# ScalarE ordering at the start of the S5 input phase: waits on the unit-save semaphores before the lag-ordered copies of u into uf

A Trainium2 kernel in raw Bass, reviewed for correctness before it was run.

## The reference

~~~python
import math
import jax, jax.numpy as jnp
from jax import lax
import numpy as np
D_MODEL = 2048
BATCH = 1
SEQ = 256
DEPTH = 2
CHUNK = 64
N_MIXERS = 2
N_GDN_LAYERS = (DEPTH + 1) // 2
N_S5_LAYERS = DEPTH // 2
GDN_K_HEADS = 16
GDN_V_HEADS = 32
GDN_HEAD_K = 128
GDN_HEAD_V = 128
GDN_CONV = 4
GDN_KEY_DIM = GDN_K_HEADS * GDN_HEAD_K
GDN_VAL_DIM = GDN_V_HEADS * GDN_HEAD_V
GDN_CONV_DIM = 2 * GDN_KEY_DIM + GDN_VAL_DIM
GDN_PROJ_DIM = GDN_CONV_DIM + GDN_VAL_DIM + 2 * GDN_V_HEADS
S5_GROUP_CH = 16
S5_GROUPS = D_MODEL // S5_GROUP_CH
S5_STATE = 64
FF_DIM = 4 * D_MODEL
PLE_DIM = 256
NORM_EPS = 1e-6
L2_EPS = 1e-6
kernel_name = 'hybrid_gdn_s5_stream_encoder'
def rms_norm(x, g):
    xf = x.astype(jnp.float32)
    y = xf * lax.rsqrt(jnp.mean(xf * xf, axis=-1, keepdims=True) + NORM_EPS)
    return (y * g.astype(jnp.float32)).astype(x.dtype)
def l2_normalize(x):
    xf = x.astype(jnp.float32)
    return xf * lax.rsqrt(jnp.sum(xf * xf, axis=-1, keepdims=True) + L2_EPS)
def causal_depthwise_conv(x, w):
    k, c = w.shape
    return lax.conv_general_dilated(
        x, w[:, None, :].astype(x.dtype), window_strides=(1,), padding=[(k - 1, 0)],
        dimension_numbers=('NWC', 'WIO', 'NWC'), feature_group_count=c)
def gated_delta_rule_chunked(q, k, v, g, beta):
    bsz, seq, nh, dk = q.shape
    dv = v.shape[-1]
    nc = seq // CHUNK
    def to_chunks(t):
        return t.reshape(bsz, nc, CHUNK, nh, -1).transpose(0, 3, 1, 2, 4)
    q, k, v = to_chunks(q), to_chunks(k), to_chunks(v)
    g = to_chunks(g[..., None])[..., 0]
    beta = to_chunks(beta[..., None])[..., 0]
    gc = jnp.cumsum(g, axis=-1)
    idx = jnp.arange(CHUNK)
    causal = idx[:, None] >= idx[None, :]
    strict = idx[:, None] > idx[None, :]
    decay = jnp.where(causal, jnp.exp(jnp.minimum(gc[..., :, None] - gc[..., None, :], 0.0)), 0.0)
    kb = k * beta[..., None]
    m = jnp.where(strict, jnp.einsum('bhnid,bhnjd->bhnij', kb, k) * decay, 0.0)
    eye = jnp.eye(CHUNK, dtype=m.dtype)
    t_inv = lax.linalg.triangular_solve(eye + m, jnp.broadcast_to(eye, m.shape),
                                        left_side=True, lower=True, unit_diagonal=True)
    u = jnp.einsum('bhnij,bhnjd->bhnid', t_inv, v * beta[..., None])
    w = jnp.einsum('bhnij,bhnjd->bhnid', t_inv, kb * jnp.exp(gc)[..., None])
    qk = jnp.where(causal, jnp.einsum('bhnid,bhnjd->bhnij', q, k) * decay, 0.0)
    g_last = gc[..., -1]
    qg = q * jnp.exp(gc)[..., None]
    kd = k * jnp.exp(g_last[..., None] - gc)[..., None]
    def step(state, xs):
        qg_n, kd_n, w_n, u_n, qk_n, gl_n = xs
        v_new = u_n - jnp.einsum('bhck,bhkv->bhcv', w_n, state)
        o_n = (jnp.einsum('bhck,bhkv->bhcv', qg_n, state)
               + jnp.einsum('bhij,bhjv->bhiv', qk_n, v_new))
        state = state * jnp.exp(gl_n)[..., None, None] + jnp.einsum('bhck,bhcv->bhkv', kd_n, v_new)
        return state, o_n
    s0 = jnp.zeros((bsz, nh, dk, dv), jnp.float32)
    xs = tuple(jnp.moveaxis(t, 2, 0) for t in (qg, kd, w, u, qk, g_last))
    _, o = lax.scan(step, s0, xs)
    return o.transpose(1, 0, 3, 2, 4).reshape(bsz, seq, nh, dv)
def gdn_mixer(hn, w_in, conv_w, a_log, dt_bias, o_norm, w_out):
    bsz, seq, _ = hn.shape
    proj = hn @ w_in
    qkv = proj[..., :GDN_CONV_DIM]
    z = proj[..., GDN_CONV_DIM:GDN_CONV_DIM + GDN_VAL_DIM]
    b = proj[..., GDN_CONV_DIM + GDN_VAL_DIM:GDN_CONV_DIM + GDN_VAL_DIM + GDN_V_HEADS]
    a = proj[..., GDN_CONV_DIM + GDN_VAL_DIM + GDN_V_HEADS:]
    qkv = jax.nn.silu(causal_depthwise_conv(qkv, conv_w))
    q = qkv[..., :GDN_KEY_DIM].reshape(bsz, seq, GDN_K_HEADS, GDN_HEAD_K)
    k = qkv[..., GDN_KEY_DIM:2 * GDN_KEY_DIM].reshape(bsz, seq, GDN_K_HEADS, GDN_HEAD_K)
    v = qkv[..., 2 * GDN_KEY_DIM:].reshape(bsz, seq, GDN_V_HEADS, GDN_HEAD_V).astype(jnp.float32)
    rep = GDN_V_HEADS // GDN_K_HEADS
    q = jnp.repeat(l2_normalize(q), rep, axis=2) * (GDN_HEAD_K ** -0.5)
    k = jnp.repeat(l2_normalize(k), rep, axis=2)
    beta = jax.nn.sigmoid(b.astype(jnp.float32))
    g = -jnp.exp(a_log.astype(jnp.float32)) * jax.nn.softplus(a.astype(jnp.float32) + dt_bias.astype(jnp.float32))
    o = gated_delta_rule_chunked(q, k, v, g, beta)
    o = rms_norm(o, o_norm) * jax.nn.silu(z.reshape(bsz, seq, GDN_V_HEADS, GDN_HEAD_V).astype(jnp.float32))
    return o.reshape(bsz, seq, GDN_VAL_DIM).astype(hn.dtype) @ w_out
def s5_mixer(hn, w_in, lam_re, lam_im, log_step, b_re, b_im, c_re, c_im, d_skip, w_out):
    bsz, seq, _ = hn.shape
    u = (hn @ w_in).astype(jnp.float32)
    ug = u.reshape(bsz, seq, S5_GROUPS, S5_GROUP_CH).astype(jnp.complex64)
    lam = lax.complex(lam_re.astype(jnp.float32), lam_im.astype(jnp.float32))
    step = jnp.exp(log_step.astype(jnp.float32))[:, None]
    lam_bar = jnp.exp(lam * step)
    b_bar = lax.complex(b_re.astype(jnp.float32), b_im.astype(jnp.float32)) * ((lam_bar - 1.0) / lam)[..., None]
    bu = jnp.einsum('bsgc,gpc->bsgp', ug, b_bar)
    a = jnp.broadcast_to(lam_bar, bu.shape)
    def combine(left, right):
        a1, x1 = left
        a2, x2 = right
        return a1 * a2, a2 * x1 + x2
    _, states = lax.associative_scan(combine, (a, bu), axis=1)
    c = lax.complex(c_re.astype(jnp.float32), c_im.astype(jnp.float32))
    y = jnp.einsum('bsgp,gcp->bsgc', states, c).real.reshape(bsz, seq, D_MODEL)
    y = y + d_skip.astype(jnp.float32) * u
    h = jax.nn.gelu(y).astype(hn.dtype)
    vg = h @ w_out
    return vg[..., :D_MODEL] * jax.nn.sigmoid(vg[..., D_MODEL:])
def squared_relu_mlp(hn, w_up, w_down):
    return jnp.square(jax.nn.relu(hn @ w_up)) @ w_down
def setup_inputs(seed: int = 0) -> dict:
    key = jax.random.key(seed)
    ks = iter(jax.random.split(key, 40))
    def normal(shape, scale):
        return jax.random.normal(next(ks), shape, jnp.float32) * scale
    def gain(shape):
        return 1.0 + normal(shape, 0.02)
    x = normal((BATCH, SEQ, D_MODEL), 1.0)
    p = normal((DEPTH, BATCH, SEQ, PLE_DIM), 1.0)
    norm_mix = gain((DEPTH, D_MODEL))
    norm_mlp = gain((DEPTH, D_MODEL))
    norm_ple = gain((DEPTH, D_MODEL))
    norm_final = gain((D_MODEL,))
    gdn_w_in = normal((N_GDN_LAYERS, D_MODEL, GDN_PROJ_DIM), D_MODEL ** -0.5)
    gdn_conv_w = normal((N_GDN_LAYERS, GDN_CONV, GDN_CONV_DIM), GDN_CONV ** -0.5)
    gdn_a_log = jnp.log(jax.random.uniform(next(ks), (N_GDN_LAYERS, GDN_V_HEADS), jnp.float32, 1.0, 16.0))
    dt = jnp.exp(jax.random.uniform(next(ks), (N_GDN_LAYERS, GDN_V_HEADS), jnp.float32,
                                    math.log(1e-3), math.log(1e-1)))
    gdn_dt_bias = dt + jnp.log(-jnp.expm1(-dt))
    gdn_o_norm = gain((N_GDN_LAYERS, GDN_HEAD_V))
    gdn_w_out = normal((N_GDN_LAYERS, GDN_VAL_DIM, D_MODEL), GDN_VAL_DIM ** -0.5)
    s5_w_in = normal((N_S5_LAYERS, D_MODEL, D_MODEL), D_MODEL ** -0.5)
    n_idx = jnp.arange(S5_STATE, dtype=jnp.float32)
    s5_lam_re = -0.5 + normal((N_S5_LAYERS, S5_GROUPS, S5_STATE), 0.01)
    s5_lam_im = math.pi * n_idx + normal((N_S5_LAYERS, S5_GROUPS, S5_STATE), 0.01)
    s5_log_step = jax.random.uniform(next(ks), (N_S5_LAYERS, S5_GROUPS), jnp.float32,
                                     math.log(1e-3), math.log(1e-1))
    s5_b_re = normal((N_S5_LAYERS, S5_GROUPS, S5_STATE, S5_GROUP_CH), (2 * S5_GROUP_CH) ** -0.5)
    s5_b_im = normal((N_S5_LAYERS, S5_GROUPS, S5_STATE, S5_GROUP_CH), (2 * S5_GROUP_CH) ** -0.5)
    s5_c_re = normal((N_S5_LAYERS, S5_GROUPS, S5_GROUP_CH, S5_STATE), S5_STATE ** -0.5)
    s5_c_im = normal((N_S5_LAYERS, S5_GROUPS, S5_GROUP_CH, S5_STATE), S5_STATE ** -0.5)
    s5_d = normal((N_S5_LAYERS, D_MODEL), 1.0)
    s5_w_out = normal((N_S5_LAYERS, D_MODEL, 2 * D_MODEL), D_MODEL ** -0.5)
    mlp_w_up = normal((DEPTH, D_MODEL, FF_DIM), D_MODEL ** -0.5)
    mlp_w_down = normal((DEPTH, FF_DIM, D_MODEL), FF_DIM ** -0.5)
    ple_w_proj = normal((DEPTH, PLE_DIM, D_MODEL), PLE_DIM ** -0.5)
    ple_w_gate = normal((DEPTH, D_MODEL, D_MODEL), D_MODEL ** -0.5)
    return {'x': x, 'p': p, 'norm_mix': norm_mix, 'norm_mlp': norm_mlp, 'norm_ple': norm_ple,
            'norm_final': norm_final, 'gdn_w_in': gdn_w_in, 'gdn_conv_w': gdn_conv_w,
            'gdn_a_log': gdn_a_log, 'gdn_dt_bias': gdn_dt_bias, 'gdn_o_norm': gdn_o_norm,
            'gdn_w_out': gdn_w_out, 's5_w_in': s5_w_in, 's5_lam_re': s5_lam_re, 's5_lam_im': s5_lam_im,
            's5_log_step': s5_log_step, 's5_b_re': s5_b_re, 's5_b_im': s5_b_im, 's5_c_re': s5_c_re,
            's5_c_im': s5_c_im, 's5_d': s5_d, 's5_w_out': s5_w_out, 'mlp_w_up': mlp_w_up,
            'mlp_w_down': mlp_w_down, 'ple_w_proj': ple_w_proj, 'ple_w_gate': ple_w_gate}
def reference(x, p, norm_mix, norm_mlp, norm_ple, norm_final, gdn_w_in, gdn_conv_w, gdn_a_log,
              gdn_dt_bias, gdn_o_norm, gdn_w_out, s5_w_in, s5_lam_re, s5_lam_im, s5_log_step,
              s5_b_re, s5_b_im, s5_c_re, s5_c_im, s5_d, s5_w_out, mlp_w_up, mlp_w_down,
              ple_w_proj, ple_w_gate):
    h = x
    for i in range(DEPTH):
        j = i // N_MIXERS
        hn = rms_norm(h, norm_mix[i])
        if i % N_MIXERS == 0:
            mix = gdn_mixer(hn, gdn_w_in[j], gdn_conv_w[j], gdn_a_log[j], gdn_dt_bias[j],
                            gdn_o_norm[j], gdn_w_out[j])
        else:
            mix = s5_mixer(hn, s5_w_in[j], s5_lam_re[j], s5_lam_im[j], s5_log_step[j],
                           s5_b_re[j], s5_b_im[j], s5_c_re[j], s5_c_im[j], s5_d[j], s5_w_out[j])
        h = h + mix.astype(h.dtype)
        h = h + squared_relu_mlp(rms_norm(h, norm_mlp[i]), mlp_w_up[i], mlp_w_down[i]).astype(h.dtype)
        gate = jax.nn.sigmoid((rms_norm(h, norm_ple[i]) @ ple_w_gate[i]).astype(jnp.float32))
        h = h + (gate * (p[i] @ ple_w_proj[i]).astype(jnp.float32)).astype(h.dtype)
    return rms_norm(h, norm_final)
_drawn_inputs = setup_inputs
def setup_inputs(seed=0):
    import zlib
    import numpy as np
    out = dict(_drawn_inputs(seed))
    spreads = {}
    factors = {'norm_mix': 2.997,
     'norm_mlp': 2.721,
     'norm_ple': 64.0,
     'norm_final': 7.443,
     'gdn_o_norm': 4.522,
     's5_lam_re': 64.0,
     's5_lam_im': 25.416,
     's5_log_step': 29.608,
     's5_b_re': 35.664,
     's5_b_im': 35.736,
     's5_c_re': 35.952,
     's5_c_im': 34.84}
    for name, (base, spread) in spreads.items():
        noise = np.random.default_rng([zlib.crc32(name.encode()), seed]).standard_normal(out[name].shape)
        drawn = base * np.exp(spread * noise) if base else spread * noise
        out[name] = __import__('jax').numpy.asarray(drawn.astype(out[name].dtype))
    for name, factor in factors.items():
        out[name] = (out[name] * factor).astype(out[name].dtype)
    return out
~~~

## The kernel before

This version failed with a data race:

~~~text
RaceCondition: Single-core race (core 0)
WRITE(uf) without proper synchronization with prior op READ(b_out) that updates b_saved to 1024, but this WRITE only waited on b_saved >= 1008. The prior op is SDMA packets on HWDGE queue of Activation (qActDynamicHW) engines 0,1,2,3,4,5,6,7,8,9,10,11,12,13,14,15 (#135 on engine 0).
Prior Instruction I-9604 : ACT DMACopy wait:S[b_copied]>=32 out=[dt.float32@b_scratch_set+2031616:[[512, 128], [1, 512]]] in=[dt.float32@b_out_set:[[512, 128], [1, 512]]] queue=qActDynamicHW mode=Copy oob_is_err=True cce_op=AluOpType.bypass single_packet=False ant_dge_precooked=True  update:S[b_saved]+=16
Current Instruction I-9941 : ACT Activation wait:S[u_turned]>=1 out=[dt.float32@uf_set:[[1024, 128], [1, 256]]] in=[dt.float32@bank6_set+256:[[512, 128], [1, 256]], 0, 1, 0] func=ActivationFunctionType.Copy  update:S[u_copied]++1
~~~

Parts that the change does not touch are left out, as marked.

~~~python
import math
from contextlib import ExitStack
import concourse.bass as bass
from concourse import mybir
ALU = mybir.AluOpType
ACT = mybir.ActivationFunctionType
F32 = mybir.dt.float32
F32R = mybir.dt.float32r
def span(x, n):
    return slice(x, x + n) if isinstance(x, int) else bass.ds(x, n)
P = 128
NT = 256
D = 2048
KT = D // P
FF = 4 * D
KH = 16
QUARTERS = 4
QK = KT // QUARTERS
EPS = 1e-6
MAGIC = 12582912.0
C_ID, C_ONE, C_U, C_SAME, C_M16, C_L1, C_L2, C_HALF, C_T, C_PAR = 0, 128, 256, 384, 512, 640, 768, 896, 1152, 1408
C_EPS = 1414
V_MIX, V_MLP, V_PLE, V_FIN, V_D = 0, 32, 64, 96, 112
H_BETA, H_NGC, H_BHALF, H_BEXP, H_KD, H_COLS = 0, 4, 8, 12, 14, 16
GDN_CHUNKS = 6 * KH
LAM_PARAMS, N_PARAMS, SIDE_PARAMS = 4, 6, 10
UNITS = 32
TWO_PI_EXACT = 2 * math.pi
TWO_PI = 6.283185
PI_BELOW = 3.1415925
TP1, TP2 = 6.28125, 2029 / 2 ** 20
TP3 = 2 * math.pi - TP1 - TP2
class Sems:
    def __init__(self, nc, ctx):
        self._nc, self._ctx, self._made = nc, ctx, {}
    def __call__(self, name):
        if name not in self._made:
            self._made[name] = self._ctx.enter_context(self._nc.semaphore(name))
        return self._made[name]
def trunk(nc, t, out):
    with ExitStack() as ctx:
        S = Sems(nc, ctx)
        def sb(name, shape, dt=F32, scope=ctx):
            return scope.enter_context(nc.sbuf_tensor(name, shape, dt))
        bank = [ctx.enter_context(nc.psum_tensor(f"bank{i}", [P, 512], F32)) for i in range(8)]
# ... lines 46 to 107 left out
        T = [gs(f"T{i}", [P, 4, P]) for i in range(4)]
# ... lines 109 to 158 left out
        h_dram = nc.dram_tensor("h_scratch", (P, KT, NT), F32, kind="Internal").ap()
        gc_dram = nc.dram_tensor("gc_scratch", (2, KH, 2 * P), F32, kind="Internal").ap()
        b_dram = nc.dram_tensor("b_scratch", (UNITS, P, 512), F32, kind="Internal").ap()
        c_dram = nc.dram_tensor("c_scratch", (UNITS, P, 4, P), F32, kind="Internal").ap()
        r_dram = nc.dram_tensor("r_scratch", (UNITS, P, 2, P), F32, kind="Internal").ap()
        k_dram = nc.dram_tensor("k_scratch", (UNITS * 64, 224), F32, kind="Internal").ap()
# ... lines 165 to 185 left out
        N_CHUNKS = n0
# ... lines 187 to 281 left out
        K_FINAL, H_FINAL = k, upd
# ... lines 283 to 305 left out
        def _(sp):
# ... lines 307 to 372 left out
            for name, (n0, t0, rounds, chunks, tiles) in plan.items():
                first = 0
                if name == "ple0":
                    first = 1
                    for j in range(4):
                        sub_loads(name, 0, j)
                        if j == 1:
                            sp.wait_ge(S("C_ready"), UNITS)
                            sp.dma_start(pn[:, :, :], t["p"][0][0].rearrange("(b p) e -> p b e", p=P)).then_inc(S("p_in"), 16)
                if name == "s5in":
                    for j in range(4):
                        sub_loads(name, 0, j)
                    sp.wait_ge(S("b_saved"), 32 * UNITS)
                    sp.wait_ge(S("c_saved"), 16 * UNITS)
                    sp.wait_ge(S("k_saved"), 16 * UNITS)
                    for m in (4, 5):
                        s5_weights(sp, m)
# ... lines 390 to 405 left out
        def _(pe):
# ... lines 407 to 694 left out
            for name, (n0, t0, rounds, chunks, tiles) in plan.items():
# ... lines 696 to 717 left out
                def product_round(i):
                    for j in range(2 if name == "s5out" and isinstance(i, int) else 0, 4):
# ... lines 720 to 739 left out
                        if name == "ple0" and j == 0 and isinstance(i, int):
                            turn_p(0)
                            pe.wait_ge(S("pT_ready"), 1)
                            pe.wait_ge(S("b_copied"), UNITS)
                            pe.wait_ge(S("k_copied"), UNITS)
                        if name[:3] == "ple":
                            l = int(name[3])
# ... lines 747 to 768 left out
        def _(se):
# ... lines 770 to 945 left out
                elif s == 11:
                    w("chunk_done", 5, 2)
                    A_(fl(nW)[:, 0:256], F[:, 0:256], scale=-1.0).then_inc(S("sides_ready"), 1)
                elif s == 12:
                    w("chunk_done", 5, 3)
                    A_(fl(state), C[:, 0:256]).then_inc(S("sides_ready"), 1)
                elif s == 14:
                    w("chunk_done", 5, 5)
                    A_(fl(osq), B[:, :], ACT.Square).then_inc(S("osq_ready"), 1)
                elif s == 21:
                    w("oy_ready")
                    A_(mid[:, span(2 * r, 2), 0:NT] if not isinstance(r, int) else mid[:, 2 * r:2 * r + 2, 0:NT],
                       oy[:, :, :].rearrange("p (a m) q -> p a (m q)", a=2)).then_inc(S("mid_hi"), 1)
            def around(r, s, last):
                n = 6 * r
                if s == 0:
                    half_copy(se, n + 4, n + 3, 1)
                elif s == 1:
                    gate_tanh(n + 2, 0, y[:, 2, :], "conv_done", 4 * r + 3)
                elif s == 4:
                    half_copy(se, n + 5, n + 4, 0)
                elif s == 6:
                    gate_tanh(n + 3, 1, y[:, 3, :], "conv_done", 4 * r + 4)
                elif s == 8:
                    gate_tanh(n + 4, 0, z[:, 0, :], "acc_freed", n + 5)
                    half_copy(se, n + 6, n + 5, 1)
                    if last:
                        gate_tanh(n + 5, 1, z[:, 1, :], "acc_freed", n + 6)
                if last:
                    return
                if s == 10:
                    gate_tanh(n + 5, 1, y[:, 0, :], "conv_done", 4 * r + 5)
                elif s == 12:
                    half_copy(se, n + 7, n + 6, 0)
                elif s == 13:
                    decays(r + 1)
                    gate_tanh(n + 6, 0, y[:, 1, :], "conv_done", 4 * r + 6)
                elif s == 15:
                    squares(r + 1, n + 7)
                elif s == 16:
                    half_copy(se, n + 8, n + 7, 1)
                elif s == 17:
                    gate_tanh(n + 7, 1, z[:, 1, :], "acc_freed", n + 8)
                elif s == 20:
                    half_copy(se, n + 9, n + 8, 0)
            def head(r, last):
                for s in range(24):
                    ahead = {17: (17, 18, 19), 18: (), 19: ()}
                    for s_ in ahead.get(s, (s,)):
                        if s_ >= 8 and last:
                            continue
                        c, q = s_ // 4, s_ % 4
                        m = 5 + c
                        if last and c == 1:
                            split_hi(se, GDN_CHUNKS, q, 0, landed_before(GDN_CHUNKS), par=0)
                        else:
                            split_hi(se, 6 * r + m, q, m % 3, 2 * r + m // 3 + 1, par=m % 2)
                    if s in (0, 4, 12, 16, 20):
                        around(r, s, last)
                        core(r, s)
                    else:
                        core(r, s)
                        around(r, s, last)
                    if s == 17:
                        if last:
                            o_lengths(r)
                            o_inverse(r)
                        else:
                            inverse_lengths(r + 1, True)
            with se.Fori(0, KH - 1) as r:
                head(r, False)
            head(KH - 1, True)
            def splits(i, name, j):
                n0, t0, rounds, chunks, tiles = plan[name]
                s = (j + 1) % 4
                n = i * 4 + (n0 + j + 1)
                first_out = name == "s5out" and isinstance(i, int)
                if first_out and j == 0:
                    return
                for q in range(QUARTERS):
                    split_hi(se, n, q, s, i + landed_before(n0 + j + 1), par=(j + 1) % 2,
                             later=q if first_out and j == 1 and q >= 2 else 0)
            def tile_post(name, i, j, tj):
                n0, t0, rounds, chunks, tiles = plan[name]
                tau = i * tiles + (t0 + tj)
                half_copy(se, i * 4 + (n0 + j + 1), tau, tj % 2, later=3 if name == "s5out" and isinstance(i, int) and j == 0 else 0)
                if name[:2] == "up":
                    tile = 32 * (2 * int(name[2]) + int(name[3]))
                    se.wait_ge(S("hidden"), i * 4 + (tile + j + 1))
                    A_(mid[:, span(i * 4 + j, 1), 0:NT], normed[:, j % 2, :]).then_inc(S("hidden_hi"), 1)
                elif name[:3] == "ple":
                    se.wait_ge(S("scaled"), i * 4 + (scaled_before[name] + j + 1))
                    A_(tanh[:, j % 2, :], summed[:, j % 2, :], ACT.Tanh, scale=0.5).then_inc(S("gate_tanh"), 1)
                elif name == "s5out" and j % 2:
                    se.wait_ge(S("acc_freed"), tau + 1)
                    A_(tanh[:, 1, :], summed[:, 1, :], ACT.Tanh, scale=0.5).then_inc(S("glu_tanh"), 1)
                if name in feeds and (name != "s5out" or j % 2):
                    k, gain = feeds[name]
                    tile = i * 4 + j if name[:3] == "ple" else i * 2 + j // 2
                    norm_feed_scalar(se, k, tile, gain, tile + (2 + h_done[name]))
            def unit_out(v):
                se.wait_ge(S("b_turned"), v + 1)
                if not isinstance(v, int) or v:
                    se.wait_ge(S("b_saved"), v * 32)
                A_(b_out[:, :], C[:, :]).then_inc(S("b_copied"), 1)
                se.wait_ge(S("k_done"), v + 1)
                if not isinstance(v, int) or v:
                    se.wait_ge(S("k_saved"), v * 16)
                A_(k_out[0:64, 96:224], Dk[0:64, 0:P]).then_inc(S("k_copied"), 1)
                se.wait_ge(S("C_ready"), v + 1)
                se.dma_start(one_of(c_dram, v), c_pow[:, :, :, 32:160].rearrange("p a r q -> p (a r) q")).then_inc(S("c_saved"), 16)
                se.wait_ge(S("b_copied"), v + 1)
                se.dma_start(one_of(b_dram, v), b_out[:, :]).then_inc(S("b_saved"), 16)
            def kernel_out(v):
                se.wait_ge(S("K_ready"), v + 1)
                se.dma_start(k_dram[idx(v * 64, 64)], k_out[0:64, :]).then_inc(S("k_saved"), 16)
            def c_turned_out(v):
                se.wait_ge(S("c_turned"), v + 1)
                if not isinstance(v, int) or v:
                    se.wait_ge(S("c_saved"), v * 16)
                A_(c_pow[:, :, :, 0:32].rearrange("p a r q -> p r a q"),
                   A[:, 0:NT].rearrange("p (r q) -> p r q", r=2)[:, :, 0:64].rearrange("p r (a q) -> p r a q", a=2)
                   ).then_inc(S("c_copied"), 1)
            def rotations(v):
                se.wait_ge(S("turns_ready"), v + 1)
                if not isinstance(v, int) or v:
                    se.wait_ge(S("b_saved"), v * 32)
                fl2 = lambda a: a.rearrange("p a n -> p (a n)")
                A_(fl2(r_out[:, 0, :, :]), fl2(chunk_turns[:, :, :]), ACT.Abs).then_inc(S("turn_sized"), 1)
                A_(fl2(r_out[:, 1, :, :]), fl2(chunk_turns[:, :, :]), ACT.Sin, scale=TWO_PI)
                se.wait_ge(S("turn_sized"), v + 1)
                A_(fl2(r_out[:, 0, :, :]), fl2(r_out[:, 0, :, :]), ACT.Sin, scale=-TWO_PI,
                   bias=tcol[:, 5:6]).then_inc(S("rot_made"), 1)
                se.wait_ge(S("rot_made"), v + 1)
                se.dma_start(one_of(r_dram, v), r_out[:, :, :, :].rearrange("p s a n -> p s (a n)")).then_inc(S("b_saved"), 16)
            def s5_unit(i, name, j):
                v = i + unit_of[name]
                if j == 0 and (not isinstance(v, int) or v):
                    unit_out(v - 1)
                if j == 1:
                    c_turned_out(v)
                if j == 2:
                    rotations(v)
                    if not isinstance(v, int) or v:
                        kernel_out(v - 1)
            def gelu(step, ct, j):
                if step == 0:
                    se.wait_ge(S("y_done"), ct + 1)
                    if not isinstance(ct, int) or ct:
                        se.wait_ge(S("z_ready"), ct)
                    A_(gl[:, 0, :], (C, Dk)[j % 2][:, 0:NT], ACT.Square, scale=math.sqrt(0.044715)).then_inc(S("gelu_sq"), 1)
                elif step == 1:
                    se.wait_ge(S("gelu_arg"), ct + 1)
                    A_(gl[:, 0, :], gl[:, 1, :], ACT.Tanh, scale=math.sqrt(2 / math.pi)).then_inc(S("gelu_tanh"), 1)
            def by_lag_out(ct, j):
                se.wait_ge(S("u_turned"), ct + 1)
                if not isinstance(ct, int) or ct >= 4:
                    se.wait_ge(S("y_done"), ct - 3)
                A_(uf[:, j, :, :].rearrange("p a c -> p (a c)"), (E, F)[j % 2][:, NT:2 * NT]).then_inc(S("u_copied"), 1)
            def s5_hi(ct, i, j):
                se.wait_ge(S("z_turned"), ct + 1)
                A_(mid[:, idx(ct), 0:NT].rearrange("p o (c t) -> p (o c) t", t=4), (E, F)[j % 2][:, 0:NT].rearrange("p (t c) -> p c t", t=4),
                   scale=0.5).then_inc(S("s5_hi"), 1)
            def back(i, j, d):
                return (i, j - d) if j >= d else (i - 1, j - d + 4)
            def s5_tile(i, j):
                n0, t0 = plan["s5in"][0:2]
                ct = i * 4 + j
                if ahead(i, j, 2):
                    half_copy(se, ct + (n0 + 3), ct + (t0 + 2), j % 2)
                if ct + 6 < KT + 4:
                    s5_weights(se, ct + 6)
                for q in range(QUARTERS):
                    if ahead(i, j, 2):
                        split_hi(se, ct + (n0 + 4), q, j, i + landed_before(n0 + j + 4), par=j % 2)
                    if q == 2 and ahead(i, j, -1):
                        gelu(0, ct - 1, (j + 3) % 4)
                if ahead(i, j, -1):
                    gelu(1, ct - 1, (j + 3) % 4)
                if ahead(i, j, 2):
                    by_lag_out(ct + 2, (j + 2) % 4)
                if ahead(i, j, -2):
                    s5_hi(ct - 2, *back(i, j, 2))
            for name, (n0, t0, rounds, chunks, tiles) in plan.items():
                last_phase = name == list(plan)[-1]
                if name[:3] == "ple":
                    l = int(name[3])
                    if l:
                        se.wait_ge(S("p_turned"), 2)
                        A_(pT[:, :, :].rearrange("p e n -> p (e n)"), E[:, :]).then_inc(S("pT_ready"), 1)
                if name == "s5in":
                    with se.Fori(0, KT // 2) as i:
                        for a in range(2):
                            norm_hi(se, i * 2 + a, gain_of[name])
                    norm_root(se, norm_of[name])
                    for c in (1, 2, 3):
                        for q in range(QUARTERS):
                            split_hi(se, n0 + c, q, c, landed_before(n0 + c), par=c % 2)
                        if c < 3:
                            half_copy(se, n0 + c, t0 + c - 1, c - 1)
                        if c > 1:
                            by_lag_out(c - 2, c - 2)
                    by_lag_out(1, 1)
                    for ct in range(KT):
                        s5_tile(ct // 4, ct % 4)
                    for step in range(2):
                        gelu(step, KT - 1, 3)
                    for j in (2, 3):
                        s5_hi(12 + j, 3, j)
                    continue
                full = rounds - 1 if last_phase else rounds
                def product_round(i):
                    for j in range(4):
                        splits(i, name, j)
                        if name in norm_of and j == 0 and isinstance(i, int):
                            norm_root(se, norm_of[name])
                        if name == "ple0" and j == 0 and isinstance(i, int):
                            se.wait_ge(S("p_turned"), 1)
                            A_(pT[:, :, :].rearrange("p e n -> p (e n)"), E[:, :]).then_inc(S("pT_ready"), 1)
                            unit_out(UNITS - 1)
                        if name == "ple0" and j == 2 and isinstance(i, int):
                            kernel_out(UNITS - 1)
                        if name in unit_of:
                            s5_unit(i, name, j)
                        if tiles == 4 or j % 2:
                            tile_post(name, i, j, j if tiles == 4 else j // 2)
                if name == "up00":
                    se.wait_ge(S("t_in"), 16)
                product_round(0)
                with se.Fori(1, full) as i:
                    product_round(i)
                if last_phase:
                    i = rounds - 1
                    for j in range(4):
                        if j < 3:
                            splits(i, name, j)
                        if tiles == 4 or j % 2:
                            tile_post(name, i, j, j if tiles == 4 else j // 2)
            norm_root(se, K_FINAL)
            for g in range(8):
                se.wait_ge(S("row_turned"), g + 1)
                A_(row_out[g], (A, B)[g % 2][:, :]).then_inc(S("row_ready"), 1)
        @block.gpsimd
        def _(gp):
            if "s5in" not in plan:
                return
            gp.dma_start(tcol[:, :], t["constants"][:, C_PAR:C_PAR + 6]).then_inc(S("t_in"), 16)
            side = []
            for tap in range(4):
                side.append((rows[64 * (tap % 2):64 * (tap % 2) + 64, 1 + tap // 2, :],
                             t["gdn_conv_w"][0][tap].rearrange("(k p) -> k p", p=P)))
            side += [(ba_w.rearrange("p (k n) -> p k n", k=KT), w_in_d[:, :, 12288:12352]),
                     (abias[:, 0, :], t["gdn_a_log"].to_broadcast([P, 32])),
                     (abias[:, 1, :], t["gdn_dt_bias"].to_broadcast([P, 32])),
                     (masks[:, :, :], t["constants"][:, C_U:C_U + 640].rearrange("p (m q) -> p m q", m=5)),
                     (upper_half[:, :], t["constants"][:, C_HALF:C_HALF + P]),
                     (onorm[:, :], t["gdn_o_norm"].rearrange("l (p o) -> (l p) o", o=1))]
            assert len(side) == SIDE_PARAMS
            for dst, src in side:
                gp.dma_start(dst, src, allow_slow_non_contiguous=dst.shape[-1] == 1).then_inc(S("side_in"), 16)
            gp.wait_ge(S("gc_turned_out"), 1)
            gp.dma_start(gc_dram.rearrange("b i q -> (b i q)").rearrange("(k p) -> k p", p=P),
                         gcT[0:64, :]).then_inc(S("gc_saved"), 16)
            gp.wait_ge(S("gc_saved"), 16)
            gp.dma_start(gcr[:, :, :].rearrange("p (b h) q -> p b (h q)", b=2), gc_rows(0)).then_inc(S("gc_saved"), 16)
            gp.wait_ge(S("t_in"), 16)
            gp.wait_ge(S("setup_vectors"), 7)
            gp.wait_ge(S("mid_lo"), 1 + KH)
            gp.dma_start(chunk_no[:, :], t["constants"][:, C_T:C_T + 64]).then_inc(S("chunks_in"), 16)
            gp.wait_ge(S("chunks_in"), 16)
            TT = gp.tensor_tensor
            done = [0]
            def step(ins, v=0, first=0):
                ins.then_inc(S("pool_step"), 1)
                done[0] += 1
                gp.wait_ge(S("pool_step"), v * UNIT_STEPS + first + done[0])
            UNIT_STEPS = 16
            gp.memset(b_pow[:, :, :, :, :].rearrange("p a r t q -> p (a r t q)"), 0.0)
            gp.memset(k_out[:, :], 0.0)
            gp.memset(c_blk[:, :, :, :].rearrange("p e g q -> p (e g q)"), 0.0)
            TT(same_ch[0:64, 0:32], ident[0:64, 0:32], ident[0:64, 32:64], ALU.add)
            re = lambda k: powers[:, 0, k - 1, :]
            im = lambda k: powers[:, 1, k - 1, :]
            p0, p1, p2, p3 = (prod[:, k // 2, (k % 2) * 64:(k % 2) * 64 + 64] for k in range(4))
            gp.tensor_copy(re(1), s5v[:, 5, :])
            gp.tensor_copy(im(1), s5v[:, 6, :])
            TT(p3, s5v[:, 0, :], s5v[:, 0, :], ALU.mult)
            step(TT(s5v[:, 1:3, :], s5v[:, 1:3, :], s5v[:, 1:3, :], ALU.add))
            TT(s5v[:, 1:3, :], s5v[:, 1:3, :], s5v[:, 1:3, :], ALU.add)
            TT(s5v[:, 0, :], p3, p3, ALU.mult)
            TT(p0, re(1), re(1), ALU.mult)
            TT(p1, im(1), im(1), ALU.mult)
            step(TT(p2, re(1), im(1), ALU.mult))
            TT(re(2), p0, p1, ALU.subtract)
            step(TT(im(2), p2, p2, ALU.add))
            TT(p0, re(2), re(1), ALU.mult)
            step(TT(p1, im(2), im(1), ALU.mult))
            TT(re(3), p0, p1, ALU.subtract)
            TT(p2, re(2), im(1), ALU.mult)
            step(TT(p3, im(2), re(1), ALU.mult))
            TT(im(3), p2, p3, ALU.add)
            TT(p0, re(2), re(2), ALU.mult)
            step(TT(p1, im(2), im(2), ALU.mult))
            TT(re(4), p0, p1, ALU.subtract)
            step(TT(p2, re(2), im(2), ALU.mult))
            step(TT(im(4), p2, p2, ALU.add))
            BASE = done[0]
            def s5_unit(v):
                done[0] = 0
                st_ = lambda ins: step(ins, v, BASE)
                some = not isinstance(v, int) or v > 0
                gp.wait_ge(S("bc_in"), v * 80 + 80)
                if some:
                    gp.wait_ge(S("c_turned"), v)
                for e in range(2):
                    mm = TT(c_blk[0:64, e, :, :], c_in[0:64, e, :].unsqueeze(1).to_broadcast([64, 2, 64]),
                            tcol[0:64, 2 * e:2 * e + 2].unsqueeze(2).to_broadcast([64, 2, 64]), ALU.mult)
                mm.then_inc(S("c_spread"), 1)
                gp.tensor_copy(d_in[0:64, 1:2], d_in[0:64, 0:1])
                gp.tensor_copy(now[:, 0:4, :], s5v[:, 1:5, idx(v * 2, 2)])
                st_(gp.tensor_copy(now[:, 4:12, :], powers[:, :, :, idx(v * 2, 2)].rearrange("p r j a -> p (r j) a")))
                co = [now[:, 2 + e, :].unsqueeze(2).to_broadcast([P, 2, 16]) for e in range(2)]
                bt = lambda e: prod[:, 0, 32 * e:32 * e + 32].rearrange("p (a e) -> p a e", a=2)
                for e, (b_, y_) in enumerate(((0, 0), (1, 1), (0, 1), (1, 0))):
                    mm = TT(bt(e), b_in[:, b_, :, :], co[y_], ALU.mult)
                st_(mm)
                if some:
                    gp.wait_ge(S("k_done"), v)
                for g in range(2):
                    rws = slice(64 * g, 64 * g + 64)
                    TT(b_pow[rws, :, 0, 0, 16 * g:16 * g + 16], bt(0)[rws], bt(1)[rws], ALU.subtract)
                    mm = TT(b_pow[rws, :, 1, 0, 16 * g:16 * g + 16], bt(2)[rws], bt(3)[rws], ALU.add)
                st_(mm)
                w3 = [now[:, 4 + 4 * ri:7 + 4 * ri, :].rearrange("p j a -> p a j").unsqueeze(3).to_broadcast([P, 2, 3, 32])
                      for ri in range(2)]
                b1 = [b_pow[:, :, ri, 0:1, :].to_broadcast([P, 2, 3, 32]) for ri in range(2)]
                q3 = [prod[:, k, 0:192].rearrange("p (a j q) -> p a j q", a=2, j=3) for k in range(2)]
                TT(q3[0], b1[0], w3[0], ALU.mult)
                st_(TT(q3[1], b1[1], w3[1], ALU.mult))
                TT(b_pow[:, :, 0, 1:4, :], q3[0], q3[1], ALU.subtract).then_inc(S("spread"), 1)
                gp.wait_ge(S("spread"), v + 1)
                TT(q3[0], b1[0], w3[1], ALU.mult)
                st_(TT(q3[1], b1[1], w3[0], ALU.mult))
                TT(b_pow[:, :, 1, 1:4, :], q3[0], q3[1], ALU.add).then_inc(S("B_ready"), 1)
                gp.wait_ge(S("B_ready"), v + 1)
                if some:
                    gp.wait_ge(S("rot_made"), v)
                hi, lo = (now[:, k, :].unsqueeze(2).to_broadcast([P, 2, 64]) for k in range(2))
                big = tcol[:, 4:5].unsqueeze(2).to_broadcast([P, 2, 64])
                tok = chunk_no[:, :].unsqueeze(1).to_broadcast([P, 2, 64])
                turn = chunk_turns[:, :, :]
                rest, whole = (prod[:, k, 0:128].rearrange("p (a c) -> p a c", a=2) for k in range(2))
                TT(turn, tok, hi, ALU.mult)
                st_(TT(rest, tok, lo, ALU.mult))
                st_(TT(whole, turn, big, ALU.add))
                st_(TT(whole, whole, big, ALU.subtract))
                st_(TT(turn, turn, whole, ALU.subtract))
                st_(TT(turn, turn, rest, ALU.add))
                st_(TT(whole, turn, big, ALU.add))
                st_(TT(whole, whole, big, ALU.subtract))
                TT(turn, turn, whole, ALU.subtract).then_inc(S("turns_ready"), 1)
                gp.wait_ge(S("turns_ready"), v + 1)
                if some:
                    kernel_diagonal(v - 1)
                st_(TT(d_blk[0:64, :], same_ch[0:64, 0:32], d_in[0:64, 1:2].to_broadcast([64, 32]), ALU.mult))
                gp.wait_ge(S("c_copied"), v + 1)
                w4 = [now[:, 4 + 4 * ri:8 + 4 * ri, :].rearrange("p j a -> p a j").unsqueeze(3).to_broadcast([P, 2, 4, 32])
                      for ri in range(2)]
                c1 = [c_pow[:, :, ri, 0:32].unsqueeze(2).to_broadcast([P, 2, 4, 32]) for ri in range(2)]
                q4 = [prod[:, k, :].rearrange("p (a j q) -> p a j q", a=2, j=4) for k in range(2)]
                cp = [c_pow[:, :, ri, 32:160].rearrange("p a (j q) -> p a j q", j=4) for ri in range(2)]
                TT(q4[0], c1[0], w4[0], ALU.mult)
                st_(TT(q4[1], c1[1], w4[1], ALU.mult))
                st_(TT(cp[0], q4[0], q4[1], ALU.add))
                TT(q4[0], c1[1], w4[0], ALU.mult)
                st_(TT(q4[1], c1[0], w4[1], ALU.mult))
                TT(cp[1], q4[0], q4[1], ALU.subtract).then_inc(S("C_ready"), 1)
                gp.wait_ge(S("C_ready"), v + 1)
                assert done[0] == UNIT_STEPS, done[0]
            def kernel_diagonal(v):
                gp.wait_ge(S("k_copied"), v + 1)
                TT(k_out[0:64, 96:128], k_out[0:64, 96:128], d_blk[0:64, :], ALU.add).then_inc(S("K_ready"), 1)
                gp.wait_ge(S("K_ready"), v + 1)
            s5_unit(0)
            with gp.Fori(1, UNITS) as v:
                s5_unit(v)
            kernel_diagonal(UNITS - 1)
            def load_b(ct, i, j):
                gp.dma_start(m_b[:, j % 2, :, :, :].rearrange("p (h a) r q -> p h (a r q)", h=2),
                             b_dram[idx(ct * 2, 2)].rearrange("h p x -> p h x")).then_inc(S(f"b_in{j % 2}"), 16)
            def load_r(ct, j):
                for h in range(2):
                    gp.dma_start(m_r[:, j % 2, :, 2 * h:2 * h + 2, :].rearrange("p s a n -> p s (a n)"),
                                 one_of(r_dram, ct * 2 + h)).then_inc(S(f"r_in{j % 2}"), 16)
            def load_c(ct, j):
                gp.dma_start(m_c[:, j % 2, :, :, :].rearrange("p (h a) r q -> p h (a r q)", h=2),
                             c_dram[idx(ct * 2, 2)].rearrange("h p x q -> p h (x q)")).then_inc(S(f"c_in{j % 2}"), 16)
                rows_ = k_dram[idx(ct * P, P)].rearrange("(a g) k -> g a k", g=32)
                for back in range(4):
                    gp.dma_start(m_t[32 * back:32 * back + 32, j % 2, :, :],
                                 rows_[:, :, 32 * back:32 * back + P]).then_inc(S(f"c_in{j % 2}"), 16)
            gp.wait_ge(S("b_saved"), 32 * UNITS)
            gp.wait_ge(S("c_saved"), 16 * UNITS)
            gp.wait_ge(S("k_saved"), 16 * UNITS)
            gp.wait_ge(S("h_updated"), 1 + h_done["ple0"])
            for j in range(2):
# ... lines 1352 to 1376 left out
        def _(ve):
# ... lines 1378 to 1384 left out
            TT, TS, STT = ve.tensor_tensor, ve.tensor_scalar, ve.scalar_tensor_tensor
# ... lines 1386 to 1727 left out
            def s5_tile(i, j):
# ... lines 1729 to 1738 left out
                V = (A, B)[a][:, :].rearrange("p (a r c) -> p a r c", a=4, r=2)
# ... lines 1740 to 1815 left out
_INS = ["x", "p", "norm_mix", "norm_mlp", "norm_ple", "norm_final", "gdn_w_in", "gdn_conv_w", "gdn_a_log",
# ... lines 1817 to 1831 left out
def kernel(**inputs):
# ... lines 1833 to 1838 left out
    for name in _INS + ["constants"]:
        a = _constants() if name == "constants" else _np.ascontiguousarray(inputs[name])
        arrays[f"in_{name}_dram"] = a
        tensors[name] = nc.dram_tensor(f"in_{name}_dram", a.shape, _mybir.dt.from_np(a.dtype), kind="ExternalInput").ap()
    out = nc.dram_tensor("out_0_dram", (1, NT, D), _mybir.dt.float32, kind="ExternalOutput").ap()
# ... lines 1844 to 1847 left out
~~~

## The change

The S5 input phase reuses on-chip memory that earlier held the staging buffers of the 32 S5 parameter units. Those buffers leave for DRAM by DMA from the ScalarE queue. The change makes ScalarE wait until every unit's B, rotation, C and kernel save has landed before it first writes `uf`. The waits use the totals that the sync and GpSimd queues already wait for.

~~~diff
--- before.py
+++ after.py
@@ -1142,8 +1142,12 @@
                         for q in range(QUARTERS):
                             split_hi(se, n0 + c, q, c, landed_before(n0 + c), par=c % 2)
                         if c < 3:
                             half_copy(se, n0 + c, t0 + c - 1, c - 1)
+                        if c == 2:
+                            se.wait_ge(S("b_saved"), 32 * UNITS)
+                            se.wait_ge(S("c_saved"), 16 * UNITS)
+                            se.wait_ge(S("k_saved"), 16 * UNITS)
                         if c > 1:
                             by_lag_out(c - 2, c - 2)
                     by_lag_out(1, 1)
                     for ct in range(KT):
~~~

## The check

The check is the build for the chip, then a run in the instruction-level simulator with its race detector on. The run must end, and the outputs must be finite and agree with the reference within bounds. The ways it can end:

A. it passes
B. a data race: two accesses to the same memory (SBUF, PSUM or DRAM) that nothing orders, a PSUM bank conflict among them
C. a semaphore race: a wait that different increments can meet, or an increment or clear that is not ordered with a wait and can change what the wait sees
D. deadlock or hang: instructions wait on each other for ever, whether the build finds the cycle, the simulator stops, or the run times out
E. NaN or inf turns up in an output or on the way
F. wrong values: finite, but they differ from the reference by more than the check allows
G. a read of memory that was never written or still holds another tile's data, or an access out of bounds
H. the build refuses the kernel: no space, an operand or instruction that the hardware rules do not allow, or a check of the builder such as low-precision accumulation
I. the chip stops the program with an error

## The review, before the run

**The reported race.** `uf` shares bytes with `b_out`. The reader is the last `se.dma_start(one_of(b_dram, v), b_out[:, :])`, which brings `b_saved` to 1024. The writer is the ACT copy in `by_lag_out(0, 0)`, which waited only for `u_turned`. The new `se.wait_ge(S("b_saved"), 32 * UNITS)` sits at `c == 2`, directly before that call, and it demands 1024. The Trainium skill's page "DMA: Bandwidth & Descriptors" says only the full increment means the data has landed. 1024 is the full total, so no partial completion can meet the wait.

**Counts.**
- `b_saved`: `rotations(v)` adds 16 and `unit_out(v)` adds 16, for 32 units, giving 1024. The last `unit_out(UNITS - 1)` runs in `ple0`, j == 0, with integer `i`, so once.
- `c_saved`: one save per `unit_out`, 32 × 16 = 512.
- `k_saved`: `kernel_out(v - 1)` for units 0 to 30, then `kernel_out(UNITS - 1)` at `ple0`, j == 2, giving 512.
- The sync and GpSimd queues already wait for these three totals, and nothing clears them here.

**Deadlock.** All the saves are issued by ScalarE before `s5in` begins. Their own waits (`b_copied`, `C_ready`, `K_ready`, `rot_made`) have passed by then. The new waits depend only on DMAs in flight, so they add no cycle.

**Other bytes under `uf`.** `uf` has 1024 floats per partition and `b_out` has 512, so `uf` covers neighbours too.
- Saves from `c_pow`, `r_out` and `k_out` are covered by the three waits.
- Pool's last write, `kernel_diagonal(UNITS - 1)`, raises `K_ready`, which ScalarE waited for in `kernel_out`.
- PE's unit work is reached through `b_turned` and `k_done`.
- ScalarE's later writes (`gl`, `mid`, and the loads from `s5_weights(se, ct + 6)`) follow the waits in program order.
- Work that depends on `u_copied` inherits the ordering.

**Earlier `b_saved` waits.** `unit_out(v)` waits for 32v although the save of rotation v can already count. `rotations(v)` waited for 32v before issuing that save, so everything older had landed. No wrong increment can meet it.

**Least trusted place: the prologue just below the edit.** The loop `for c in (1, 2, 3)` with `if c > 1: by_lag_out(c - 2, c - 2)` copies tile 0 at c = 2 and tile 1 at c = 3. Then `by_lag_out(1, 1)` copies tile 1 again. `u_copied` therefore reads 3 after tile 1 and 4 after tile 2. A consumer waiting for `ct + 1` would be released one copy early from tile 2 on. Tile 1's second write could also overlap its first reader.

The second copy writes the same values if F is unchanged, so it matters only for ordering.
- *Banks E and F:* turning u(ct) depends on `half_copy` for tile ct. For ct ≥ 3 that runs in ScalarE's tile ct − 2, after `by_lag_out(ct - 1)`. The bank being reused held copy ct − 2, so it is safe despite the extra count.
- *Slots of `uf`:* a PE read in tile ct that follows chunk ct + 3 has waited for a split issued after copy ct, so it is covered. A read of slot ct + 1 in tile ct is covered only if it comes after the turn of u(ct + 2). The PE lines are not shown, so this stays open.

Slot reuse is guarded by `y_done >= ct - 3`, which is unaffected by the extra count.

**Numerics, shapes, space.** No operand, dtype or allocation changes. Values can move only through ordering.

The edit closes the reported race and adds no hazard. The remaining doubt is a second race further into this phase, most likely through the extra `u_copied`.

A 0.47, B 0.36, C 0.02, D 0.04, E 0.01, F 0.06, G 0.02, H 0.01, I 0.01

Forecast: A

## The result

The version failed with a data race.

~~~text
RaceCondition: Single-core race (core 0)
WRITE(uf) without proper synchronization with prior op WRITE(uf) which is Activation instruction #2525, but this WRITE is only synchronized with Activation instructions through #2519.
Prior Instruction I-9955 : ACT Activation wait:S[u_turned]>=2 out=[dt.float32@uf_set+256:[[1024, 128], [1, 256]]] in=[dt.float32@bank7_set+256:[[512, 128], [1, 256]], 0, 1, 0] func=ActivationFunctionType.Copy  update:S[u_copied]++1
Current Instruction I-9957 : ACT Activation wait:S[u_turned]>=2 out=[dt.float32@uf_set+256:[[1024, 128], [1, 256]]] in=[dt.float32@bank7_set+256:[[512, 128], [1, 256]], 0, 1, 0] func=ActivationFunctionType.Copy  update:S[u_copied]++1
~~~

## The repair

A later version passed the same check. Against the failing version:

~~~diff
--- before.py
+++ after.py
@@ -1143,19 +1143,18 @@
                             split_hi(se, n0 + c, q, c, landed_before(n0 + c), par=c % 2)
                         if c < 3:
                             half_copy(se, n0 + c, t0 + c - 1, c - 1)
                         if c == 2:
                             se.wait_ge(S("b_saved"), 32 * UNITS)
                             se.wait_ge(S("c_saved"), 16 * UNITS)
                             se.wait_ge(S("k_saved"), 16 * UNITS)
                         if c > 1:
                             by_lag_out(c - 2, c - 2)
-                    by_lag_out(1, 1)
                     for ct in range(KT):
                         s5_tile(ct // 4, ct % 4)
                     for step in range(2):
                         gelu(step, KT - 1, 3)
                     for j in (2, 3):
                         s5_hi(12 + j, 3, j)
                     continue
                 full = rounds - 1 if last_phase else rounds
                 def product_round(i):
~~~

## Why

The faulty line is `by_lag_out(1, 1)`, which stands after the prologue loop and which the change did not touch. Inside the loop, `if c > 1:` guards `by_lag_out(c - 2, c - 2)`. That call makes copy 0 at c = 2 and copy 1 at c = 3, and the line after the loop then makes copy 1 a second time.

The message matches these two calls operand for operand.
- `u_turned>=2` is `ct + 1` with ct = 1.
- `uf_set+256` is slot j = 1, since a slot holds 256 floats.
- `bank7_set+256` is the second half of the odd bank of `(E, F)[j % 2]`. Copy 0, seen in the earlier failure as I-9941, read `bank6_set+256`.
- No other call gives ct = 1, because the tiles start with `by_lag_out(ct + 2, ...)`, and that is copy 2 at the first tile.

Nothing orders the second write after the first. For ct = 1 the helper's only wait is `se.wait_ge(S("u_turned"), ct + 1)`, since the `y_done` wait starts at ct = 4. The first copy needed the same value, so at the second copy the wait is already met and says nothing about the first one's completion. The first copy raises `u_copied`, but ScalarE does not wait for it between the two calls. The detector therefore knows Activation progress only through #2519, while the prior write is #2525. Between two copies on ScalarE it does not take the order of issue as completion.

The failing change is sound as far as the runs show. Its `b_saved` wait for 32 × 32 = 1024 answers the first message, in which the write to slot 0 had waited only for 1008. The duplicate already stood in that earlier version. That run reported copy 0, which comes before both copies 1 in ScalarE's code, so the duplicate was not reached in the report.

The repair deletes the extra call. It leaves one write to slot 1 in the prologue, so the pair in the message no longer exists. It also corrects the count of `u_copied`: two copies in the prologue and fourteen in the tiles (2 to 15) make 16, one for each of the KT tiles, where the failing version would make 17. This is a cure and does not merely silence the check. A wait on `u_copied` before the second copy would probably quiet the message too (not run), but it would leave the count one too high.

The three waits on `b_saved`, `c_saved` and `k_saved` stand unchanged in the passing version and have nothing to do with this second race. The first message shows only that `b_saved` was needed. Whether the `c_saved` and `k_saved` waits are needed is not settled, because no run has the `b_saved` wait without them.

Also not settled is whether the extra `u_copied` would have released a reader too early. The lines that wait on it are left out, and the run stopped before any such error was reported.

## On a chip

Probably little harm comes from the reported pair itself: both copies take the same bytes to the same place as long as bank F is not refilled between them (the PE lines are left out), and the Trainium skill's page on the Vector engine records stale data for same-engine reads after writes without a semaphore but no measurement of one write after another. The surplus `u_copied` could do real harm if a consumer trusts it for tile 2 onward, but those lines are left out, so this rests on the code's count alone.

## The review in hindsight

The review found the right line and named it the least trusted place, gave B 0.36, and yet forecast A. The sentence "The second copy writes the same values if F is unchanged, so it matters only for ordering" is true; the step that went wrong is what came after it. Ordering is what the race detector tests, and the review did not ask whether the second write was ordered after the first. It looked for an early release through `u_copied`, for an overlap with a reader and at the reuse of banks and slots, and left the two writes themselves unexamined.

The printed code gave a hint. `rotations` puts `se.wait_ge(S("turn_sized"), v + 1)` between two ScalarE writes of the same half of `r_out`, though the engine is the same; the second of them also reads that half, so the wait serves the read as well. `by_lag_out` has no such wait. With ct = 1 its only wait, `u_turned` at 2, was already met when the first copy started, and the `y_done` guard does not apply. That shows an unordered pair without the PE lines, on which the review left its doubt.

The closing statement that the edit adds no hazard was fair, but it answered a narrower question than whether the version passes.

## What to carry to other kernels

When a race is repaired, read the lines just after the repaired access as if no run had reached them, because the earlier report may have hidden a second fault that was already there. Where a loop and a line after it both call the same helper, list the arguments trip by trip and look for a call made twice. For two writes by one engine other than TensorE to the same bytes, look for an explicit drain between them or a wait that cannot be met before the first one has completed; a wait that was already met when the first started does not order the pair, and equal values do not excuse the pair before the race detector.
